# A change to a kernel

A Trainium2 kernel in Tile for eight cores. Each change is traced through the code before it is run; then its result is given, and at the end why.

## The inputs

From the reference program:

~~~python
D_MODEL = 1024
BATCH = 1
SEQ = 512
DEPTH = 2
CHUNK = 64
N_META = 16
Q_BLOCK = 128
PAD = Q_BLOCK - N_META
N_A_LAYERS = DEPTH // 2
N_B_LAYERS = DEPTH - N_A_LAYERS
RMS_EPS = 1e-6
GN_EPS = 1e-5
ROPE_THETA = 10000.0
MASK_VALUE = -1e30
RET_HEADS = 4
RET_QK_DIM = D_MODEL // RET_HEADS
RET_V_DIM = 2 * D_MODEL // RET_HEADS
RET_IN = 2 * RET_HEADS * RET_QK_DIM + 2 * RET_HEADS * RET_V_DIM
MLA_HEADS = 8
MLA_NOPE = 128
MLA_ROPE = 64
MLA_V = 128
MLA_Q_RANK = 768
MLA_KV_RANK = 512
FFN_HIDDEN = ((8 * D_MODEL + 3 * 256 - 1) // (3 * 256)) * 256
kernel_name = "yoco_retention_mla_meta_chunk_causal_trunk"
_drawn_inputs = setup_float32
def setup_float32(seed: int = 0) -> dict:
    key = jax.random.key(0)
    ks = jax.random.split(key, 24)
    f32 = jnp.float32
    res = (2 * DEPTH) ** -0.5
    def w(k, shape, fan_in, scale=1.0):
        return jax.random.normal(k, shape, f32) * (fan_in ** -0.5) * scale
    def gain(k, shape):
        return 1.0 + 0.02 * jax.random.normal(k, shape, f32)
    return {
        "x": jax.random.normal(ks[0], (BATCH, SEQ, D_MODEL), f32),
        "meta": jax.random.normal(ks[1], (N_META, D_MODEL), f32),
        "norm_mix_g": gain(ks[2], (DEPTH, D_MODEL)),
        "norm_ffn_g": gain(ks[3], (DEPTH, D_MODEL)),
        "ret_w_in": w(ks[4], (N_A_LAYERS, D_MODEL, RET_IN), D_MODEL),
        "ret_gn_g": gain(ks[5], (N_A_LAYERS, RET_HEADS * RET_V_DIM)),
        "ret_w_o": w(ks[6], (N_A_LAYERS, RET_HEADS * RET_V_DIM, D_MODEL), RET_HEADS * RET_V_DIM, res),
        "mla_norm_kv_g": gain(ks[7], (D_MODEL,)),
        "mla_w_kv_a": w(ks[8], (D_MODEL, MLA_KV_RANK + MLA_ROPE), D_MODEL),
        "mla_kv_a_norm_g": gain(ks[9], (MLA_KV_RANK,)),
        "mla_w_kv_b": w(ks[10], (MLA_KV_RANK, MLA_HEADS * (MLA_NOPE + MLA_V)), MLA_KV_RANK),
        "mla_w_q_a": w(ks[11], (N_B_LAYERS, D_MODEL, MLA_Q_RANK), D_MODEL),
        "mla_q_a_norm_g": gain(ks[12], (N_B_LAYERS, MLA_Q_RANK)),
        "mla_w_q_b": w(ks[13], (N_B_LAYERS, MLA_Q_RANK, MLA_HEADS * (MLA_NOPE + MLA_ROPE)), MLA_Q_RANK),
        "mla_w_o": w(ks[14], (N_B_LAYERS, MLA_HEADS * MLA_V, D_MODEL), MLA_HEADS * MLA_V, res),
        "ffn_w1": w(ks[15], (DEPTH, D_MODEL, FFN_HIDDEN), D_MODEL),
        "ffn_w3": w(ks[16], (DEPTH, D_MODEL, FFN_HIDDEN), D_MODEL),
        "ffn_w2": w(ks[17], (DEPTH, FFN_HIDDEN, D_MODEL), FFN_HIDDEN, res),
        "final_g": gain(ks[18], (D_MODEL,)),
    }
def setup_float32(seed=0):
    import zlib
    import numpy as np
    out = dict(_drawn_inputs(seed))
    spreads = {}
    factors = {'norm_mix_g': 4.311,
     'norm_ffn_g': 5.255,
     'ret_gn_g': 8.0,
     'mla_norm_kv_g': 8.0,
     'mla_kv_a_norm_g': 8.0,
     'mla_q_a_norm_g': 8.0,
     'final_g': 2.907}
    for name, (base, spread) in spreads.items():
        noise = np.random.default_rng([zlib.crc32(name.encode()), seed]).standard_normal(out[name].shape)
        drawn = base * np.exp(spread * noise) if base else spread * noise
        out[name] = __import__('jax').numpy.asarray(drawn.astype(out[name].dtype))
    for name, factor in factors.items():
        out[name] = (out[name] * factor).astype(out[name].dtype)
    return out
def setup_inputs():
    return {k: jnp.asarray(v).astype(jnp.bfloat16) for k, v in setup_float32(0).items()}
~~~

## The kernel

This version passes the check below. Parts that the changes do not touch are left out, as marked.

~~~python
import math
from contextlib import ExitStack
import numpy as np
import concourse.bass as bass
from concourse import mybir
from concourse.replica_groups import get_cc_xor_peer_info
G8 = [list(range(8))]
ALL = ("core_a", "core_b", "hbm")
F32 = mybir.dt.float32
F16 = mybir.dt.float16
BF = mybir.dt.bfloat16
I32 = mybir.dt.int32
AF = mybir.ActivationFunctionType
ALU = mybir.AluOpType
AX = mybir.AxisListType
SYNC = mybir.DependencyInfo(mybir.DependencyClass.Sync, mybir.DependencyReason.DATA)
def input_shard_spec():
    return {
        "ffn_w1": (None, None, ALL),
        "ffn_w3": (None, None, ALL),
        "ffn_w2": (None, ALL, None),
        "mla_w_kv_b": (None, ALL),
        "mla_w_q_b": (None, None, ALL),
        "mla_w_o": (None, ALL, None),
        "ret_gn_g": (None, ALL),
        "ret_w_o": (None, ALL, None),
    }
def _tables():
    def rope(dim):
        inv = (1.0 / (np.float32(10000.0) ** (np.arange(0, dim, 2, dtype=np.float32) / np.float32(dim)))).astype(np.float32)
        ang = np.arange(528, dtype=np.float32)[:, None] * inv[None, :]
        return np.cos(ang).astype(np.float32).T, np.sin(ang).astype(np.float32).T
# ... lines 33 to 53 left out
def kernel(tc, ins, outs):
    nc = tc.nc
    out = outs[0]
    t_ret, t_mla, t_own, t_dec, t_decm = [
        nc.inline_tensor(a, name=n) for a, n in zip(_tables(), ["t_ret", "t_mla", "t_own", "t_dec", "t_decm"])
    ]
    t_id = nc.inline_tensor(np.eye(128, dtype=np.float16), name="t_id")
    with ExitStack() as stack:
# ... lines 62 to 65 left out
        ET = mybir.EngineType
        stack.enter_context(tc.manual_schedule(engines={ET.PE, ET.DVE, ET.Activation, ET.Pool, ET.SP}))
        def T(shape, dt, name):
            return sb.tile(shape, dt, name=name)
        def W(shape, dt, tag, bufs=1):
            return wk.tile(shape, dt, name=tag, tag=tag, bufs=bufs)
        clk = {e: 4200.0 for e in ("pe", "dve", "act", "pool", "dma")}
        recs, touched, avail, ring = {}, {}, {}, {"mm": [], "tp": []}
        def span(ap):
            name, off, pat = ap.tensor.name, ap.offset, ap.ap
            if not isinstance(off, int):
                return name, 0, 1 << 30
            es = 4 if ap.dtype in (F32, I32) else 2
            lo = off % pat[0][0] if pat[0][0] else off
            return name, lo * es, (lo + sum((c - 1) * st for st, c in pat[1:]) + 1) * es
        def ready(ap):
            name, lo, hi = span(ap)
            return max([t for a, b, t in recs.get(name, ()) if a < hi and b > lo], default=0.0)
        def wrote(ap, t):
            name, lo, hi = span(ap)
            recs[name] = [x for x in recs.get(name, ()) if x[0] < lo or x[1] > hi] + [(lo, hi, t)]
            touched[name] = max(touched.get(name, 0.0), t)
        def is_ap(x):
            return hasattr(x, "ap") and hasattr(x, "tensor")
        def issue(eng, out_, ins_, cost, lat):
            t = max([clk[eng], avail.get(out_.tensor.name, 0.0)] + [ready(a) for a in ins_]) + cost
            clk[eng] = t
            for a in ins_:
                touched[a.tensor.name] = max(touched.get(a.tensor.name, 0.0), t)
            wrote(out_, t + lat)
            return t
        class Queue:
            def __init__(self, eng, obj):
                self.eng, self.obj = eng, obj
# ... lines 100 to 119 left out
        V, S, G = Queue("dve", nc.vector), Queue("act", nc.scalar), Queue("pool", nc.gpsimd)
        def psum_tile(pool, shape, dt, tag, bufs):
            t = pool.tile(shape, dt, tag=tag, name=tag)
            nm = t[:].tensor.name
            ring[tag].append(nm)
            if len(ring[tag]) > bufs:
                avail[nm] = touched.get(ring[tag][-1 - bufs], 0.0)
            return t
        def mm_ps(dt=F32):
            return psum_tile(pm, [128, 512 if dt == F32 else 1024], dt, "mm", 6)
        def tp_ps(dt=F16):
            return psum_tile(pt, [128, 1024], dt, "tp", 2)
        turn = {"a": 0}
        def pick(cols):
            turn["a"] = 1 - turn["a"]
            return "a" if turn["a"] else "d"
        def evict(out_, in_, cols=256):
            if pick(cols) == "a":
                S.copy(out_, in_)
            else:
                V.tensor_copy(out=out_, in_=in_)
        def evict_scaled(out_, in_, scale, cols=256):
            if pick(cols) == "a":
                S.activation(out_, in_, AF.Copy, scale=scale)
            else:
                V.tensor_scalar(out=out_, in0=in_, scalar1=scale, scalar2=None, op0=ALU.mult)
        last_mm = [None]
        def matmul(out_, lhsT, rhs, start, stop):
            cols = 1
            for c in out_.shape[1:]:
                cols *= c
            issue("pe", out_, [lhsT, rhs], max(28.0, cols / 1.95) * (4 if lhsT.dtype == F32 else 1), 200.0)
            last_mm[0] = nc.tensor.matmul(out_, lhsT=lhsT, rhs=rhs, start=start, stop=stop)
        def transpose(out_, in_, ident):
            issue("pe", out_, [in_, ident], max(30.0, out_.shape[-1] / 1.95) * (2 if in_.dtype == F32 else 1), 200.0)
            last_mm[0] = nc.tensor.transpose(out_, in_, ident)
        wz = T([128, 512], BF, "wz")
        V.memset(wz[:], 0.0)
        def warm(n, cols=512):
            ps = mm_ps()
            clk["pe"] = max(clk["pe"], avail.get(ps[:].tensor.name, 0.0))
            for _ in range(n):
                nc.tensor.matmul(ps[:, 0:cols], lhsT=wz[:, 0:128], rhs=wz[:, 0:cols], start=True, stop=True)
# ... lines 163 to 165 left out
        done = set()
        def load(o_, i_, ns):
            d = nc.sync.dma_start(out=o_, in_=i_)
            if last_mm[0] is not None:
                tc.add_manual_dep(d.ins, last_mm[0].ins.name, SYNC, reason="load pacing")
            clk["dma"] = max(clk["dma"], clk["pe"] + 1300) + ns
            wrote(o_, clk["dma"] + 900)
        def pump(now):
            if not pending and len(ffw) == 1 and {"ffn00", "ffn01"} <= done:
                ffw.append(load_ffn(1))
            while pending and now >= dma_at[0] and (pending[0][3] is None or pending[0][3] in done):
                o_, i_, ns, _ = pending.pop(0)
                load(o_, i_, ns)
                dma_at[0] = max(dma_at[0], now) + (1.15 if now < 45000 else 2.5) * ns
        def flush():
            while pending:
                load(*pending.pop(0)[0:3])
        class Wait:
            def __init__(self, hi=False, cond=None, stage=False, on=()):
                self.hi, self.cond, self.stage, self.on = hi, cond, stage, [a if is_ap(a) else a[:] for a in on]
        GO = Wait()
# ... lines 187 to 210 left out
        NO = [34, 32]
# ... lines 212 to 223 left out
        def sent(out_ap, ins_, nbytes):
            t = issue("pool", out_ap, ins_, 60.0, 0.0)
            clk["dma"] = max(clk["dma"], t + 500) + max(50.0, nbytes / 362.0)
            wrote(out_ap, clk["dma"] + 450)
        def exchange(out_ap, in_ap, **kw):
            s = cc.sems[slot[0]]
            slot[0] += 1
            es = 4 if in_ap.dtype == F32 else 2
            sent(out_ap, [in_ap], math.prod(in_ap.shape) * es * (8 if "repeat" in kw else 1))
            inc = cc.remote_dma_broadcast_einops(out_ap, in_ap, remote_sem=s, **kw)
            cc.wait_inc(s, inc, acquire=[out_ap])
        def pair_swap(buf):
            s = cc.sems[slot[0]]
            slot[0] += 1
            sent(buf[:], [buf[:]], 128 * 2 * buf.shape[2])
            for arm in tc.SwitchCoreId([ET.Pool], n=128):
                peer = get_cc_xor_peer_info(arm.logical, 1, node_id_4=arm.node_id_4)
                mine = buf[:, arm.logical % 2, :]
                cc.remote_dma(mine, mine, remote_sem=s, pid=peer.peer_pid, routing_id=peer.peer_routing_id, dma_engine_mask=peer.peer_dma_mask)
            cc.wait_inc(s, 16, acquire=[buf[:]])
        dma = nc.sync.dma_start
        x = ins["x"][0]
        xt = [W([128, 1024], BF, "src%d%d" % (i // 2, i % 2)) for i in range(4)]
        xm = T([16, 1024], BF, "xm")
        idh = T([128, 128], F16, "idh")
        GR = {}
# ... lines 250 to 260 left out
        ]:
            GR[nm] = (row, n)
            gsrc.append((g_all[row : row + n, :], ap))
            row += n
        ng = row
# ... lines 266 to 270 left out
        S.dma_start(out=idh[:], in_=t_id[:, :])
        dma(out=xt[0][:], in_=x[0:128, :])
        S.dma_start(out=xm[:], in_=ins["meta"][:, :])
        dma(out=xt[1][:], in_=x[128:256, :])
        pid = nc.sync.partition_id()
        hd = pid // 2
        w_in = ins["ret_w_in"][0]
        def W_load(name, ap, kt, cols, step=8):
            step = min(step, kt)
            t = T([128, kt, cols], BF, name)
            v = ap.rearrange("(k p) c -> p k c", p=128)
            for k in range(0, kt, step):
                dma(out=t[:, k : k + step, :], in_=v[:, k : k + step, :])
            return t
        wqk = W_load("wqk", w_in[:, bass.ds((pid % 2) * 1024 + hd * 256, 256)], 8, 256, 4)
        dma(out=xt[2][:], in_=x[256:384, :])
        dma(out=xt[3][:], in_=x[384:512, :])
        rcs = T([128, 2, 528], F16, "rcs")
        dma(out=rcs[:], in_=t_ret[:, :, :])
        wv = W_load("wv", w_in[:, bass.ds(pid * 256 + 2048, 256)], 8, 256)
        dec = T([128, 512], F32, "dec")
        dma(out=dec[:], in_=t_dec[bass.ds(pid, 1), :, :].rearrange("o p c -> (o p) c"))
        decm = T([16, 528], F32, "decm")
        dma(out=decm[:], in_=t_decm[bass.ds(pid, 1), :, :].rearrange("o p c -> (o p) c"))
        for o_, i_ in gsrc:
            nc.gpsimd.dma_start(out=o_, in_=i_)
        wg = W_load("wg", w_in[:, bass.ds(pid * 256 + 4096, 256)], 8, 256)
        wro = W_load("wro", ins["ret_w_o"][0], 2, 1024)
        xo = T([66, 1024], BF, "xo")
        dma(out=xo[0:32, :], in_=x[bass.ds(pid * 32, 32), :])
        dma(out=xo[32:34, :], in_=ins["meta"][bass.ds(pid * 2, 2), :])
        dma(out=xo[34:66, :], in_=x[bass.ds(pid * 32 + 256, 32), :])
        own_cs = T([128, 66], F32, "own_cs")
        dma(out=own_cs[:], in_=t_own[bass.ds(pid, 1), :, :].rearrange("o p c -> (o p) c"))
        def later(out_, in_, nbytes, need=None):
            pending.append((out_, in_, nbytes / 330.0, need))
        def later_w(name, ap, kt, cols, alloc=None, step=2, pool=sb, at=None):
            if at is None:
                t = pool.tile([128, kt, alloc or cols], BF, name=name)
            else:
                t = flat[at[0]][:, at[1] : at[1] + kt * (alloc or cols)].rearrange("p (k c) -> p k c", k=kt)
            v = ap.rearrange("(k p) c -> p k c", p=128)
            for k in range(0, kt, step):
                later(t[:, k : k + step, 0:cols], v[:, k : k + step, :], 256.0 * step * cols)
            return t
        def load_ffn(l):
            a = later_w("w1", ins["ffn_w1"][l], 8, 352, step=2, pool=wk)
            b = later_w("w3", ins["ffn_w3"][l], 8, 352, step=2, pool=wk)
            c = W([128, 3, 1024], BF, "w2")
            for k in range(2):
                later(c[:, k, :], ins["ffn_w2"][l, 128 * k : 128 * k + 128, :], 262144.0)
            later(c[0:96, 2, :], ins["ffn_w2"][l, 256:352, :], 196608.0)
            return a, b, c
        ffw.append(load_ffn(0))
        for _ in range(4):
            o_, i_, _, _ = pending.pop(0)
            dma(out=o_, in_=i_)
        wkva = later_w("wkva", ins["mla_w_kv_a"], 8, 576, 640, at=(1, 0))
        wqa = later_w("wqa", ins["mla_w_q_a"][0], 8, 768, step=1, at=(0, 0))
# ... lines 330 to 337 left out
        ones_b = T([128, 128], BF, "ones_b")
        idf = T([128, 128], F32, "idf")
        ones_f = T([128, 128], F32, "ones_f")
        ma = T([1, 128], BF, "ma")
        mb = T([1, 64], BF, "mb")
# ... lines 343 to 345 left out
        V.memset(mhalf[:], -0.5)
        V.memset(ones_f[:], 1.0)
        S.activation(junk_a[0:1, 0:1], ones_f[0:1, 0:1], AF.Silu)
        for s in ss:
# ... lines 350 to 356 left out
        V.tensor_copy(out=idb[:], in_=idh[:])
        V.tensor_copy(out=idf[:], in_=idh[:])
        gT = T([128, 64], F32, "gT")
        gT0 = T([128, 8], F32, "gT0")
        def g_of(nm):
            a, n = GR[nm]
            return gT[:, a : a + n]
# ... lines 364 to 378 left out
        def bc_mid(ap2, k):
            return ap2.unsqueeze(1).to_broadcast([128, k, ap2.shape[1]])
        def bc_last(ap2, n):
            return ap2.unsqueeze(2).to_broadcast([128, ap2.shape[1], n])
        NT = [272, 256]
        coff = [0, 272]
        A2A_NS, A2A_GAP, STAT_NS = 1900.0, 900.0, 2000.0
        def tok_tiles(half):
            return [(0, 128), (1, 128), (4, 16)] if half == 0 else [(2, 128), (3, 128)]
        def tcol(i):
            return 256 if i == 4 else 128 * (i % 2)
        hT = [T([128, 8, 34], F32, "hT0"), T([128, 8, 32], F32, "hT1")]
        hnT = [T([128, 8, n], F16, "hnT%d" % n) for n in NT]
# ... lines 392 to 395 left out
        KT = T([128, 528], F16, "KT")
        KR = T([64, 528], F16, "KR")
        VV = T([128, 5, 128], F16, "VV")
# ... lines 399 to 401 left out
        def col_sums(ps, o, sq):
            kt, n = sq.shape[1], sq.shape[2]
            for k in range(kt):
                matmul(ps[:, o : o + n], ones_b[:], sq[:, k, :], k == 0, k == kt - 1)
        def mean_rstd(half, sq, dim):
            n = sq.shape[2]
            v = W([128, n], F32, "ms%d" % half)
            ps = mm_ps()
            col_sums(ps, 0, sq)
            V.tensor_scalar(out=v[:], in0=ps[:, 0:n], scalar1=1.0 / dim, scalar2=1e-6, op0=ALU.mult, op1=ALU.add)
            return newton_rsqrt(v[:], n, "%d" % half)
        def pre_gain(dst, h, g):
            V.tensor_tensor(out=dst, in0=h, in1=bc_last(g, h.shape[2]), op=ALU.mult)
        def view8(t, w):
            if len(t.shape) == 3:
                t = t[:].rearrange("p r c -> p (r c)")
            return t[:, 0 : 8 * w].rearrange("p (r c) -> p r c", r=8)
        def absorb(half, n, parts, consume):
# ... lines 420 to 434 left out
            return sq
        def apply(dst, t, rstd):
            V.tensor_tensor(out=dst, in0=t[:], in1=bc_mid(rstd, t.shape[1]), op=ALU.mult)
        def out_proj(half, n, nk, lhs, rhs):
            N = 8 * n
            per = 512 // N
            parts = []
            for c in range(2):
                src = W([128, 8, 4, n], F16, "src%d%d" % (half, c))
                for i, d in enumerate(range(4 * c, 4 * c + 4, per)):
                    ps = mm_ps()
                    for e in range(per):
                        for k in range(nk):
# ... lines 448 to 450 left out
                    if nk > 1 or half == 0:
                        S.copy(o_, pv)
                    else:
                        V.tensor_copy(out=o_, in_=pv)
                    if d + per < 4 * c + 4:
                        yield Wait(hi=nk < 3)
                dst = view8(a2a[half][c], 4 * n)
                exchange(dst, src[:].rearrange("p s d t -> p s (d t)"), rearrange="R p S c -> S p R c")
                parts.append(dst)
                if c == 0:
                    yield Wait(hi=nk < 3)
            yield Wait(hi=True, stage=True, on=[parts[0]])
            return parts
        def norm_gather(half, n, gname, red):
            g = g_of(gname)
            X = []
            def consume(c, h, cs):
                hn = W([128, 4, n], F16, "hn%d%d" % (half, c))
                pre_gain(hn[:], h, g[:, cs])
                def send():
                    dst = view8(hg[half][c], 4 * n)
                    exchange(dst, hn[:].rearrange("p d t -> p (d t)"), repeat="R p f -> S p R f")
                    X.append(dst.rearrange("p r (d t) -> p r d t", t=n))
                return hn, send
            sq = yield from absorb(half, n, red, consume)
            yield Wait(hi=True, on=[sq])
            rstd = mean_rstd(half, sq, 1024.0)
            yield Wait(hi=True, on=[rstd])
            rd = view8(rg[half], n)
            exchange(rd, rstd[:], repeat="R p f -> S p R f")
            yield Wait(stage=True, on=[hg[half][0][:, 0 : 32 * n], hg[half][1][:, 0 : 32 * n]])
            return (lambda k: X[k // 4][:, :, k % 4, :]), rd
        xst = [None, None]
        def prep(half, fill=()):
            n = NT[half]
            tiles = tok_tiles(half)
            fill = list(fill)
            for d in range(8):
                if d in (2, 4) and fill:
                    fill.pop(0)()
                tp = tp_ps(BF) if d % 2 else mm_ps(BF)
                for ti, (i, p) in enumerate(tiles):
                    src = xm if i == 4 else xt[i]
                    transpose(tp[:, tcol(i) : tcol(i) + p], src[:, 128 * d : 128 * d + 128], idb[0:p, 0:p])
                if d % 2:
                    S.activation(hnT[half][:, d, :], tp[:, 0:n], AF.Copy, scale=gT0[:, d : d + 1])
                else:
                    V.tensor_scalar(out=hnT[half][:, d, :], in0=tp[:, 0:n], scalar1=gT0[:, d : d + 1], scalar2=None, op0=ALU.mult)
        def x_square(half, ti, eng):
            i, p = tok_tiles(half)[ti]
            src = xm[:] if i == 4 else xt[i][:]
            s = ss[half][0:p, ti : ti + 1]
            if eng == "a":
                S.activation(junk_a[0:p, :], src, AF.Square, accum_out=s)
            else:
                V.scalar_tensor_tensor(out=junk_d[0:p, :], in0=src, scalar=1.0, in1=src, op0=ALU.mult, op1=ALU.mult, accum_out=s)
        def x_rstd(half):
            tiles = tok_tiles(half)
            nt = len(tiles)
            s = ss[half]
            V.tensor_scalar(out=s[:], in0=s[:], scalar1=1.0 / 1024, scalar2=1e-6, op0=ALU.mult, op1=ALU.add)
            xst[half] = newton_rsqrt(s[:], nt, "x%d" % half), T([128, nt, 128], F16, "dgx%d" % half)
        def x_diag(half):
            rs, dgs = xst[half]
            for ti, (i, p) in enumerate(tok_tiles(half)):
                V.tensor_scalar(out=dgs[0:p, ti, 0:p], in0=idh[0:p, 0:p], scalar1=rs[0:p, ti : ti + 1], scalar2=None, op0=ALU.mult)
        def tables(half, dgs):
            n = NT[half]
            ps = mm_ps()
            for ti, (i, p) in enumerate(tok_tiles(half)):
                matmul(ps[:, tcol(i) : tcol(i) + p], ones_b[0:p, :], dgs[0:p, ti, 0:p], True, True)
            tab = T([128, 2, n], F16, "tab%d" % half)
            V.tensor_tensor(out=tab[:], in0=rcs[:, :, coff[half] : coff[half] + n], in1=bc_mid(ps[:, 0:n], 2), op=ALU.mult)
            return tab
        def vproj(half, ti):
            i, p = tok_tiles(half)[ti]
            ps = mm_ps()
            for k in range(8):
                matmul(ps[0:p, 0:256], hnT[half][:, k, tcol(i) : tcol(i) + p], wv[:, k, :], k == 0, k == 7)
            return ps
        def v_evict(half, ti, ps):
            i, p = tok_tiles(half)[ti]
            S.activation(Vt[0:p, i, :], ps[0:p, 0:256], AF.Copy, scale=xst[half][0][0:p, ti : ti + 1])
        def qk_proj(half):
            n = NT[half]
            raw = W([128, 2, n], F16, "raw%d" % half, 2)
            for m in range(2):
                ps = mm_ps()
                for k in range(8):
                    matmul(ps[:, 0:n], wqk[:, k, 128 * m : 128 * m + 128], hnT[half][:, k, :], k == 0, k == 7)
                S.copy(raw[:, m, :], ps[:, 0:n])
            return raw
        def rope_send(half, raw):
            n = NT[half]
            tab = tables(half, xst[half][1])
            cos, sin = tab[:, 0, :], tab[:, 1, :]
            t = W([128, 4, n], F16, "rt%d" % half)
            own = [qk[half][:, bass.ds(vpar, 1), a * n : a * n + n].rearrange("p o t -> p (o t)") for a in range(2)]
            V.tensor_tensor(out=t[:, 0, :], in0=raw[:, 0, :], in1=cos, op=ALU.mult)
            V.tensor_tensor(out=t[:, 1, :], in0=raw[:, 1, :], in1=sin, op=ALU.mult)
            V.tensor_tensor(out=t[:, 2, :], in0=raw[:, 0, :], in1=sin, op=ALU.mult)
            V.tensor_tensor(out=t[:, 3, :], in0=raw[:, 1, :], in1=cos, op=ALU.mult)
            V.tensor_tensor(out=own[0], in0=t[:, 0, :], in1=t[:, 1, :], op=ALU.subtract)
            V.tensor_tensor(out=own[1], in0=t[:, 2, :], in1=t[:, 3, :], op=ALU.add)
            pair_swap(qk[half])
        def gate(half, ti):
            i, p = tok_tiles(half)[ti]
            ps = mm_ps()
            for k in range(8):
                matmul(ps[0:p, 0:256], hnT[half][:, k, tcol(i) : tcol(i) + p], wg[:, k, :], k == 0, k == 7)
            S.activation(sg[0:p, i, :], ps[0:p, 0:256], AF.Silu, scale=xst[half][0][0:p, ti : ti + 1])
        def start():
            tp = tp_ps(BF)
            transpose(tp[:, 0:8], g_mix0[:], idb[0:8, 0:8])
            V.tensor_copy(out=gT0[:], in_=tp[:, 0:8])
            x_square(0, 0, "a")
            prep(0)
            x_square(0, 1, "d")
            x_square(0, 2, "a")
            x_square(1, 1, "d")
            raw = qk_proj(0)
            x_rstd(0)
            vps = []
            prep(1, [lambda: x_diag(0), lambda: vps.append(vproj(0, 0))])
            rope_send(0, raw)
            x_square(1, 0, "a")
            raw = qk_proj(1)
            x_rstd(1)
            load_now(2)
            v_evict(0, 0, vps[0])
            v_evict(0, 1, vproj(0, 1))
            x_diag(1)
            rope_send(1, raw)
            load_now(2)
            v_evict(0, 2, vproj(0, 2))
            load_now(2)
            gate(0, 0)
        def load_now(n):
            for _ in range(n):
                load(*pending.pop(0)[0:3])
        def finish_start():
            tp = tp_ps(BF)
            transpose(tp[:, 0:ng], g_all[0:ng, :], idb[0:ng, 0:ng])
            V.tensor_copy(out=gT[:, 0:ng], in_=tp[:, 0:ng])
            tpx = tp_ps(BF)
            for d in range(8):
                transpose(tpx[:, 66 * d : 66 * d + 66], xo[:, 128 * d : 128 * d + 128], idb[0:66, 0:66])
            tv = tpx[:, 0:528].rearrange("p (d t) -> p d t", t=66)
            S.copy(hT[0][:], tv[:, :, 0:34])
            S.copy(hT[1][:], tv[:, :, 34:66])
        def retention(half):
            n = NT[half]
            tiles = tok_tiles(half)
            if half:
                yield Wait(cond=lambda: "core0" in done)
                for ti in range(2):
                    v_evict(1, ti, vproj(1, ti))
                    yield GO
                gate(1, 0)
                yield GO
                gate(1, 1)
                finish_start()
                yield GO
            yield Wait(hi=True, on=[qk[half]])
            osg = W([128, 3, 256], F16, "fa%d" % half)
            q0 = 256 * half
            scs = {}
            ps = mm_ps()
            for k in range(2):
                matmul(ps[0:16, 0:n], kT[0][:, k, 256:272], qT[half][:, k, :], k == 0, k == 1)
            scm = T([16, n], F16, "scm%d" % half)
            V.tensor_tensor(out=scm[:], in0=ps[0:16, 0:n], in1=decm[:, coff[half] : coff[half] + n], op=ALU.mult)
            for j in range(2 * half + 2):
                lo = max(128 * j, q0)
                w = q0 + 256 - lo
                ps = mm_ps()
                for k in range(2):
                    matmul(ps[:, 0:w], kT[j // 2][:, k, 128 * (j % 2) : 128 * (j % 2) + 128], qT[half][:, k, lo - q0 : 256], k == 0, k == 1)
                s = T([128, w], F16, "sc%d_%d" % (half, j))
                V.tensor_tensor(out=s[:], in0=ps[:, 0:w], in1=dec[:, lo - 128 * j : lo - 128 * j + w], op=ALU.mult)
                scs[j] = (s, lo)
                yield GO
            ops = []
            if half == 0:
                gate(0, 1)
            yield Wait(hi=half == 0, on=[s, Vt])
            for ti, (i, p) in enumerate(tiles):
                ps = mm_ps()
                last = i == 4
                matmul(ps[0:p, 0:256], scm[:, tcol(i) : tcol(i) + p], Vt[0:16, 4, :], True, last)
                if not last:
                    for j in range(i + 1):
                        s, lo = scs[j]
                        matmul(ps[:, 0:256], s[:, 128 * i - lo : 128 * i - lo + 128], Vt[:, j, :], False, j == i)
                bs = W([128, 6], F32, "bs%d" % half, 3)
                ops.append(ps)
                V.bn_stats(out=bs[0:p, :], in_=ps[0:p, 0:256])
                V.bn_aggr(out=st[half][0:p, 2 * ti : 2 * ti + 2], in_=bs[0:p, :])
                if half or ti:
                    yield GO
            exchange(st_all[half][:], st[half][:], repeat="R p f -> S p R f")
            if half == 0:
                gate(0, 2)
            for ti, (i, p) in enumerate(tiles):
                V.tensor_tensor(out=osg[0:p, ti, :], in0=ops[ti][0:p, 0:256], in1=sg[0:p, i, :], op=ALU.mult)
            done.add("core%d" % half)
            yield Wait(hi=True, on=[st_all[half]])
            nt = len(tiles)
            s0 = st_all[half][:, bass.ds(vpb, 1), :].rearrange("p a (t b) -> p (a t) b", b=2)
            s1 = st_all[half][:, bass.ds(vpb + 1, 1), :].rearrange("p a (t b) -> p (a t) b", b=2)
            nmu, df, va = W([128, nt], F32, "mu%d" % half), W([128, nt], F32, "df%d" % half), W([128, nt], F32, "va%d" % half)
            sm = W([128, nt, 2], F32, "smv%d" % half)
            V.tensor_tensor(out=df[:], in0=s0[:, :, 0], in1=s1[:, :, 0], op=ALU.subtract)
            V.tensor_tensor(out=sm[:], in0=s0, in1=s1, op=ALU.add)
            V.scalar_tensor_tensor(out=df[:], in0=df[:], scalar=0.25, in1=df[:], op0=ALU.mult, op1=ALU.mult)
            V.tensor_scalar(out=nmu[:], in0=sm[:, :, 0], scalar1=-0.5, scalar2=None, op0=ALU.mult)
            V.scalar_tensor_tensor(out=va[:], in0=sm[:, :, 1], scalar=0.5, in1=df[:], op0=ALU.mult, op1=ALU.add)
            V.tensor_scalar(out=va[:], in0=va[:], scalar1=1e-5, scalar2=None, op0=ALU.add)
            gr = newton_rsqrt(va[:], nt, "g%d" % half)
            yield Wait(hi=True, on=[gr])
            actT = T([128, 2, 8, NO[half]], F16, "actT%d" % half)
            gg = g_of("gn")
            ng_ = W([128, nt], F32, "ngn%d" % half)
            G.tensor_tensor(out=ng_[:], in0=nmu[:], in1=gr[:], op=ALU.mult)
            dg = W([128, nt, 2, 128], F16, "gnd%d" % half)
            for ti, (i, p) in enumerate(tiles):
                V.tensor_scalar(out=dg[0:p, ti, 0, 0:p], in0=idh[0:p, 0:p], scalar1=gr[0:p, ti : ti + 1], scalar2=None, op0=ALU.mult)
                S.activation(dg[0:p, ti, 1, 0:p], idh[0:p, 0:p], AF.Copy, scale=ng_[0:p, ti : ti + 1])
            yield Wait(hi=True, on=[dg, osg])
            ps = mm_ps()
            pe = mm_ps() if half == 0 else None
            for v in range(2):
                for ti, (i, p) in enumerate(tiles):
                    o_ = pe[:, 16 * v : 16 * v + 16] if i == 4 else ps[:, 256 * v + tcol(i) : 256 * v + tcol(i) + p]
                    matmul(o_, osg[0:p, ti, 128 * v : 128 * v + 128], dg[0:p, ti, 0, 0:p], True, False)
# ... lines 686 to 688 left out
            if half == 0:
                for v in range(2):
                    evict_scaled(actT[:, v, :, 32:34], pe[:, 16 * v : 16 * v + 16].rearrange("p (r t) -> p r t", t=2), gg[:, v : v + 1])
            yield Wait(hi=True, on=[actT])
            return (yield from out_proj(half, NO[half], 2, lambda k, d: wro[:, k, 128 * d : 128 * d + 128], lambda k: actT[:, k, :, :]))
        def ffn(half, n, l, X):
            yield Wait(cond=lambda: len(ffw) > l)
            X, R = X
            w1, w3, w2 = ffw[l]
            N = 8 * n
            a = W([128, 3, N], F16, "fa%d" % half)
            ft = W([128, 6, N], F16, "ft%d" % half)
            for m in range(3):
                c = 128 if m < 2 else 96
                u1, u3 = mm_ps(), mm_ps()
                for k in range(8):
                    matmul(u1[0:c, 0:N], w1[:, k, 128 * m : 128 * m + c], X(k), k == 0, k == 7)
# ... lines 706 to 727 left out
        def partner_cols():
            flush()
            G.tensor_copy(out=wkva[:, :, 576:608], in_=wkva[:, :, 544:576])
            G.tensor_copy(out=wkva[:, :, 608:640], in_=wkva[:, :, 512:544])
            G.tensor_copy(out=wqb[:, :, 192:224], in_=wqb[:, :, 160:192])
            G.tensor_copy(out=wqb[:, :, 224:256], in_=wqb[:, :, 128:160])
        def mla_a(half, red):
            n = NO[half]
            hq, hk = W([128, 8, n], F16, "hq%d" % half), W([128, 8, n], F16, "hk%d" % half)
            def consume(c, h, cs):
                pre_gain(hk[:, cs, :], h, g_of("kv")[:, cs])
                pre_gain(hq[:, cs, :], h, g_of("mix1")[:, cs])
            sq = yield from absorb(half, n, red, consume)
            yield Wait(hi=True, on=[sq, hk])
            pm3 = mm_ps()
            col_sums(pm3, 0, sq)
            pk = mm_ps()
            for m in range(5):
                for k in range(8):
# ... lines 747 to 753 left out
            S.activation(s4[:], pkv[:, 0:4, :], AF.Square)
            pq = mm_ps()
            for m in range(6):
                if m == 3:
# ... lines 758 to 773 left out
            V.tensor_tensor(out=kr[:], in0=t1[:], in1=t2[:], op=ALU.add)
            yield Wait(hi=True, on=[s4, s6])
            col_sums(pm3, n, s4)
            col_sums(pm3, 2 * n, s6)
            for z, dim in ((1, 512.0), (2, 768.0)):
                V.scalar_tensor_tensor(out=v[:, z * n : z * n + n], in0=pm3[:, z * n : z * n + n], scalar=1.0 / dim, in1=e0[:], op0=ALU.mult, op1=ALU.add)
            rr = W([64, n], F32, "rr%d" % half)
            newton_rsqrt(v[:], 3 * n, "a%d" % half, outs=[(kx[:, 0:2, :].rearrange("p a t -> p (a t)"), n, 3 * n)])
            y, a = nrt["a%d" % half]
            V.scalar_tensor_tensor(out=rr[:], in0=a[0:64, 0:n], scalar=1.5, in1=y[0:64, 0:n], op0=ALU.add, op1=ALU.mult)
            V.tensor_tensor(out=kx[0:64, 2, :], in0=kr[:], in1=rr[:], op=ALU.mult)
            yield Wait(hi=True, on=[kx])
            exchange(rg[half][:], kx[:].rearrange("p m t -> p (m t)"), repeat="R p f -> S p R f")
            yield Wait(hi=True, on=[gat[half]])
            return half
        scale = 192.0 ** -0.5
        scale_f = T([1, 1], F32, "scale_f")
        V.memset(scale_f[:], scale)
        rkey = T([128, 5], F32, "rkey")
        def mla_attn(half, C):
            n = NO[half]
            x0 = 16 + 256 * half
            C = gat[half][:].rearrange("p r (m t) -> p r m t", t=n)
            R2 = rg[half][:].rearrange("p r (m t) -> p r m t", t=n)
            cv = W([128, 4, NT[half]], F16, "rt%d" % half)
            for k in range(4):
                evict(cv[:, k, 0:256].rearrange("p (r t) -> p r t", t=32), C[:, :, 6 + k, 0:32], 130)
            if half == 0:
                S.copy(cv[:, :, 256:272].rearrange("p k (r t) -> p k r t", t=2), C[:, :, 6:10, 32:34].rearrange("p r k t -> p k r t"))
            qn, qr = T([128, 256], F16, "qn%d" % half), T([64, 256], F16, "qr%d" % half)
            p0, p1 = mm_ps(), mm_ps()
            for j, ps in ((1, p1), (0, p0)):
                for k in range(6):
# ... lines 807 to 810 left out
            V.tensor_tensor(out=t2[:], in0=p1[64:128, 0:256], in1=tab[64:128], op=ALU.mult)
            S.copy(qn[:], p0[:, 0:256])
            V.tensor_tensor(out=qr[:], in0=t1[:], in1=t2[:], op=ALU.add)
            ps = mm_ps()
            for k in range(4):
                matmul(ps[:, 0 : 8 * n], wkvb[:, k, 0:128], C[:, :, 6 + k, :], k == 0, k == 3)
            tiles = tok_tiles(half)
            yield Wait(hi=True, on=[cv])
            pvv = mm_ps()
            for ti, (i, p) in enumerate(tiles):
                for k in range(4):
                    matmul(pvv[0:p, 128 * ti : 128 * ti + 128], cv[:, k, tcol(i) : tcol(i) + p], wkvb[:, k, 128:256], k == 0, k == 3)
            S.copy(VV[:, 2 * half : 2 * half + 2, :], pvv[:, 0:256].rearrange("p (a c) -> p a c", c=128))
            if half == 0:
                S.copy(VV[0:16, 4, :], pvv[0:16, 256:384])
            yield Wait(hi=True, stage=True, on=[rg[half]])
            def v3(ap):
                return ap.rearrange("p (r t) -> p r t", t=32)
            pv = ps[:, 0 : 8 * n].rearrange("p (r t) -> p r t", t=n)
            V.tensor_tensor(out=v3(KT[:, x0 : x0 + 256]), in0=pv[:, :, 0:32], in1=R2[:, :, 0, 0:32], op=ALU.mult)
            if half == 0:
                V.tensor_tensor(out=KT[:, 0:16].rearrange("p (r t) -> p r t", t=2), in0=pv[:, :, 32:34], in1=R2[:, :, 0, 32:34], op=ALU.mult)
                S.copy(KR[:, 0:16].rearrange("p (r t) -> p r t", t=2), R2[0:64, :, 2, 32:34])
            S.copy(v3(KR[:, x0 : x0 + 256]), R2[0:64, :, 2, 0:32])
            rv = W([128, 2], F32, "rv%d" % half)
            rk = W([1, 2, 272], F32, "rk%d" % half)
            S.copy(rk[:, :, 0:256].rearrange("p z (r t) -> p z r t", t=32), R2[0:1, :, 0:2, 0:32].rearrange("p r z t -> p z r t"))
            if half == 0:
                S.copy(rk[:, 0, 256:272].rearrange("p (r t) -> p r t", t=2), R2[0:1, :, 0, 32:34])
            done.add("kt%d" % half)
            yield Wait(hi=True, cond=lambda: "kt0" in done, on=[KT[:, x0 : x0 + 256], KR[:, x0 : x0 + 256], qr, qn])
            oT = T([128, 256], F16, "oT%d" % half)
            es, dgs = [], []
            info = []
            for tt in range(2):
                Tq = 2 * half + tt
                nk = 16 + 128 * (Tq + 1)
                segs = [(0, nk)] if nk <= 512 else [(0, 264), (264, 528)]
                qs = slice(128 * tt, 128 * tt + 128)
                mx, nm, sm, rc = [W([128, 2], F32, "%s%d%d" % (z, half, tt)) for z in ("mx", "nm", "sm", "rc")]
                sps = []
                for si, (a, b) in enumerate(segs):
                    ps = mm_ps()
                    last = b == nk
                    matmul(ps[:, 0 : b - a], qn[:, qs], KT[:, a:b], True, False)
                    matmul(ps[:, 0 : b - a], qr[:, qs], KR[:, a:b], False, not last)
                    if last:
                        matmul(ps[:, nk - 64 - a : nk - a], ma[:], mb[:], False, True)
                    V.tensor_reduce(out=mx[:, si : si + 1], in_=ps[:, 0 : b - a], axis=AX.X, op=ALU.max)
                    sps.append(ps)
                if len(segs) == 2:
                    V.tensor_tensor(out=mx[:, 0:1], in0=mx[:, 0:1], in1=mx[:, 1:2], op=ALU.max)
                if tt == 0:
                    pr = mm_ps()
                    for q in range(2):
                        matmul(pr[:, q : q + 1], rk[:, 1, 128 * q : 128 * q + 128], scale_f[:], True, True)
                        matmul(pr[:, 2 + q : 3 + q], rk[:, 0, 128 * q : 128 * q + 128], ones_f[0:1, 0:1], True, True)
                    if half == 0:
                        matmul(pr[0:16, 4:5], rk[:, 0, 256:272], ones_f[0:1, 0:1], True, True)
                    S.copy(rv[:], pr[:, 0:2])
                    S.copy(rkey[:, 2 * half : 2 * half + 2], pr[:, 2:4])
                    if half == 0:
                        S.copy(rkey[0:16, 4:5], pr[0:16, 4:5])
                V.tensor_scalar(out=nm[:, 0:1], in0=mx[:, 0:1], scalar1=rv[:, tt : tt + 1], scalar2=-1.0, op0=ALU.mult, op1=ALU.mult)
                e = W([128, 528], F16, "%s%d" % (("e", "fa")[tt], half))
                info.append((segs, sps, nm, sm, rc, e))
            for tt, (segs, sps, nm, sm, rc, e) in enumerate(info):
                for si, (a, b) in enumerate(segs):
                    S.activation(e[:, a:b], sps[si][:, 0 : b - a], AF.Exp, bias=nm[:, 0:1], scale=rv[:, tt : tt + 1], accum_out=sm[:, si : si + 1])
                es.append(e)
            done.add("kv%d" % half)
            yield Wait(hi=True, cond=lambda: "kv0" in done, on=es)
            for tt, (segs, sps, nm, sm, rc, e) in enumerate(info):
                if len(segs) == 2:
                    V.tensor_tensor(out=sm[:, 0:1], in0=sm[:, 0:1], in1=sm[:, 1:2], op=ALU.add)
                V.reciprocal(out=rc[:, 0:1], in_=sm[:, 0:1])
                dg = W([128, 128], F16, "dg%d%d" % (half, tt))
                V.tensor_scalar(out=dg[:], in0=idh[:], scalar1=rc[:, 0:1], scalar2=None, op0=ALU.mult)
                dgs.append(dg)
            yield Wait(hi=True, on=dgs)
            eTs = []
            for tt in range(2):
                Tq = 2 * half + tt
                e, dg = es[tt], dgs[tt]
                eT = W([128, 5, 128], F16, "raw%d" % half, 2)
                ps = mm_ps()
                for j in range(Tq + 1):
                    matmul(ps[:, 128 * j : 128 * j + 128], e[:, 16 + 128 * j : 144 + 128 * j], dg[:], True, True)
                pe = mm_ps()
                matmul(pe[0:16, 0:128], e[:, 0:16], dg[:], True, True)
                V.tensor_tensor(out=eT[:, 0 : Tq + 1, :], in0=ps[:, 0 : 128 * (Tq + 1)].rearrange("p (j q) -> p j q", q=128), in1=bc_last(rkey[:, 0 : Tq + 1], 128), op=ALU.mult)
                S.activation(eT[0:16, 4, :], pe[0:16, 0:128], AF.Copy, scale=rkey[0:16, 4:5])
                eTs.append(eT)
                yield Wait(hi=True, on=[] if tt == 0 else eTs)
            for tt in range(2):
                Tq = 2 * half + tt
                eT = eTs[tt]
                po = mm_ps()
                matmul(po[:, 0:128], VV[0:16, 4, :], eT[0:16, 4, :], True, False)
                for j in range(Tq + 1):
                    matmul(po[:, 0:128], VV[:, j, :], eT[:, j, :], False, j == Tq)
                S.copy(oT[:, 128 * tt : 128 * tt + 128], po[:, 0:128])
            if half:
                S.activation(junk_a[0:1, 0:1], ones_f[0:1, 0:1], AF.Silu)
            yield Wait(hi=True, on=[oT])
            return (yield from out_proj(half, 32, 1, lambda k, d: wo[:, 128 * d : 128 * d + 128], lambda k: oT[:]))
        def final(half, red):
            t = W([128, 8, 32], F32, "na%d0" % half)
            tps = [mm_ps(), mm_ps()]
            def consume(c, h, cs):
                pre_gain(t[:, cs, :], h, g_of("fin")[:, cs])
            sq = yield from absorb(half, 32, red, consume)
            yield Wait(hi=True, on=[sq])
            pst = mm_ps()
            for k in range(8):
                matmul(pst[0:32, 0:1], sq[:, k, :], ones_b[:, 0:1], k == 0, k == 7)
            v = W([32, 1], F32, "fv%d" % half)
            V.tensor_scalar(out=v[:], in0=pst[0:32, 0:1], scalar1=1.0 / 1024, scalar2=1e-6, op0=ALU.mult, op1=ALU.add)
            for d in range(8):
                transpose(tps[d // 4][0:32, 128 * (d % 4) : 128 * (d % 4) + 128], t[:, d, :], idf[:])
            rf = newton_rsqrt(v[:], 1, "f%d" % half, 32)
            yo = W([32, 1024], BF, "junka" if half else "junkd")
# ... lines 933 to 938 left out
        def program(half):
            red = yield from retention(half)
            X = yield from norm_gather(half, NO[half], "ffn0", red)
            red = yield from ffn(half, NO[half], 0, X)
            C = yield from mla_a(half, red)
            red = yield from mla_attn(half, C)
            X = yield from norm_gather(half, 32, "ffn1", red)
            red = yield from ffn(half, 32, 1, X)
            yield from final(half, red)
# ... lines 948 to 951 left out
~~~

## The check

Each version is built for the chip and then run in the instruction-level simulator with its race detector on. The run must end, and the outputs must be finite and agree with the reference within bounds. A version can fail by a data race, a semaphore race, a deadlock, NaN or inf, wrong values, a read of memory that it has not written, or a refusal by the build. The simulator fills memory that was never written with NaN and refuses most reads of bytes that still belong to an earlier tile. Tile gives a tile its slot at its first write; tiles of one tag take their slots in the order in which the code first writes them, while other ready work may be reordered; a deadlock over slots is found when the kernel is built.

## Change 1, to the kernel above

~~~diff
--- before.py
+++ after.py
@@ -283,18 +283,18 @@
                 dma(out=t[:, k : k + step, :], in_=v[:, k : k + step, :])
             return t
         wqk = W_load("wqk", w_in[:, bass.ds((pid % 2) * 1024 + hd * 256, 256)], 8, 256, 4)
+        wv = W_load("wv", w_in[:, bass.ds(pid * 256 + 2048, 256)], 8, 256, 4)
+        rcs = T([128, 2, 528], F16, "rcs")
+        dma(out=rcs[:], in_=t_ret[:, :, :])
+        wg = W_load("wg", w_in[:, bass.ds(pid * 256 + 4096, 256)], 8, 256)
         dma(out=xt[2][:], in_=x[256:384, :])
         dma(out=xt[3][:], in_=x[384:512, :])
-        rcs = T([128, 2, 528], F16, "rcs")
-        dma(out=rcs[:], in_=t_ret[:, :, :])
-        wv = W_load("wv", w_in[:, bass.ds(pid * 256 + 2048, 256)], 8, 256)
         dec = T([128, 512], F32, "dec")
         dma(out=dec[:], in_=t_dec[bass.ds(pid, 1), :, :].rearrange("o p c -> (o p) c"))
         decm = T([16, 528], F32, "decm")
         dma(out=decm[:], in_=t_decm[bass.ds(pid, 1), :, :].rearrange("o p c -> (o p) c"))
         for o_, i_ in gsrc:
             nc.gpsimd.dma_start(out=o_, in_=i_)
-        wg = W_load("wg", w_in[:, bass.ds(pid * 256 + 4096, 256)], 8, 256)
         wro = W_load("wro", ins["ret_w_o"][0], 2, 1024)
         xo = T([66, 1024], BF, "xo")
         dma(out=xo[0:32, :], in_=x[bass.ds(pid * 32, 32), :])
@@ -481,15 +481,11 @@
             yield Wait(stage=True, on=[hg[half][0][:, 0 : 32 * n], hg[half][1][:, 0 : 32 * n]])
             return (lambda k: X[k // 4][:, :, k % 4, :]), rd
         xst = [None, None]
-        def prep(half, fill=()):
+        def prep(half, ds):
             n = NT[half]
-            tiles = tok_tiles(half)
-            fill = list(fill)
-            for d in range(8):
-                if d in (2, 4) and fill:
-                    fill.pop(0)()
+            for d in ds:
                 tp = tp_ps(BF) if d % 2 else mm_ps(BF)
-                for ti, (i, p) in enumerate(tiles):
+                for i, p in tok_tiles(half):
                     src = xm if i == 4 else xt[i]
                     transpose(tp[:, tcol(i) : tcol(i) + p], src[:, 128 * d : 128 * d + 128], idb[0:p, 0:p])
                 if d % 2:
@@ -531,15 +527,12 @@
         def v_evict(half, ti, ps):
             i, p = tok_tiles(half)[ti]
             S.activation(Vt[0:p, i, :], ps[0:p, 0:256], AF.Copy, scale=xst[half][0][0:p, ti : ti + 1])
-        def qk_proj(half):
+        def qk_proj(half, raw, m):
             n = NT[half]
-            raw = W([128, 2, n], F16, "raw%d" % half, 2)
-            for m in range(2):
-                ps = mm_ps()
-                for k in range(8):
-                    matmul(ps[:, 0:n], wqk[:, k, 128 * m : 128 * m + 128], hnT[half][:, k, :], k == 0, k == 7)
-                S.copy(raw[:, m, :], ps[:, 0:n])
-            return raw
+            ps = mm_ps()
+            for k in range(8):
+                matmul(ps[:, 0:n], wqk[:, k, 128 * m : 128 * m + 128], hnT[half][:, k, :], k == 0, k == 7)
+            S.copy(raw[:, m, :], ps[:, 0:n])
         def rope_send(half, raw):
             n = NT[half]
             tab = tables(half, xst[half][1])
@@ -564,23 +557,18 @@
             transpose(tp[:, 0:8], g_mix0[:], idb[0:8, 0:8])
             V.tensor_copy(out=gT0[:], in_=tp[:, 0:8])
             x_square(0, 0, "a")
-            prep(0)
+            prep(0, range(8))
             x_square(0, 1, "d")
             x_square(0, 2, "a")
-            x_square(1, 1, "d")
-            raw = qk_proj(0)
             x_rstd(0)
-            vps = []
-            prep(1, [lambda: x_diag(0), lambda: vps.append(vproj(0, 0))])
+            raw = W([128, 2, NT[0]], F16, "raw0", 2)
+            qk_proj(0, raw, 0)
+            qk_proj(0, raw, 1)
+            v0 = vproj(0, 0)
+            x_diag(0)
             rope_send(0, raw)
-            x_square(1, 0, "a")
-            raw = qk_proj(1)
-            x_rstd(1)
-            load_now(2)
-            v_evict(0, 0, vps[0])
+            v_evict(0, 0, v0)
             v_evict(0, 1, vproj(0, 1))
-            x_diag(1)
-            rope_send(1, raw)
             load_now(2)
             v_evict(0, 2, vproj(0, 2))
             load_now(2)
@@ -602,14 +590,27 @@
             n = NT[half]
             tiles = tok_tiles(half)
             if half:
-                yield Wait(cond=lambda: "core0" in done)
+                raw = W([128, 2, n], F16, "raw1", 2)
+                for d in range(0, 8, 2):
+                    prep(1, (d, d + 1))
+                    yield GO
+                x_square(1, 0, "a")
+                x_square(1, 1, "d")
+                yield Wait(on=[hnT[1]])
+                for m in range(2):
+                    qk_proj(1, raw, m)
+                    yield GO
+                x_rstd(1)
+                yield Wait(on=[xst[1][0]])
+                x_diag(1)
+                yield Wait(on=[xst[1][1]])
+                rope_send(1, raw)
                 for ti in range(2):
                     v_evict(1, ti, vproj(1, ti))
                     yield GO
                 gate(1, 0)
                 yield GO
                 gate(1, 1)
-                finish_start()
                 yield GO
             yield Wait(hi=True, on=[qk[half]])
             osg = W([128, 3, 256], F16, "fa%d" % half)
@@ -651,6 +652,7 @@
             exchange(st_all[half][:], st[half][:], repeat="R p f -> S p R f")
             if half == 0:
                 gate(0, 2)
+                finish_start()
             for ti, (i, p) in enumerate(tiles):
                 V.tensor_tensor(out=osg[0:p, ti, :], in0=ops[ti][0:p, 0:256], in1=sg[0:p, i, :], op=ALU.mult)
             done.add("core%d" % half)
@@ -787,8 +789,7 @@
             yield Wait(hi=True, on=[gat[half]])
             return half
         scale = 192.0 ** -0.5
-        scale_f = T([1, 1], F32, "scale_f")
-        V.memset(scale_f[:], scale)
+        junk_f = W([128, 128], F32, "junk_f")
         rkey = T([128, 5], F32, "rkey")
         def mla_attn(half, C):
             n = NO[half]
@@ -833,10 +834,10 @@
                 S.copy(KR[:, 0:16].rearrange("p (r t) -> p r t", t=2), R2[0:64, :, 2, 32:34])
             S.copy(v3(KR[:, x0 : x0 + 256]), R2[0:64, :, 2, 0:32])
             rv = W([128, 2], F32, "rv%d" % half)
-            rk = W([1, 2, 272], F32, "rk%d" % half)
-            S.copy(rk[:, :, 0:256].rearrange("p z (r t) -> p z r t", t=32), R2[0:1, :, 0:2, 0:32].rearrange("p r z t -> p z r t"))
-            if half == 0:
-                S.copy(rk[:, 0, 256:272].rearrange("p (r t) -> p r t", t=2), R2[0:1, :, 0, 32:34])
+            def token_scale(dst, z, r0, sc):
+                V.scalar_tensor_tensor(out=junk_f[:].rearrange("p (r t) -> p r t", t=32), in0=R2[:, r0 : r0 + 4, z, 0:32], scalar=sc, in1=idf[:].rearrange("p (r t) -> p r t", t=32), op0=ALU.mult, op1=ALU.mult, accum_out=dst)
+            for tt in range(2):
+                token_scale(rv[:, tt : tt + 1], 1, 4 * tt, scale)
             done.add("kt%d" % half)
             yield Wait(hi=True, cond=lambda: "kt0" in done, on=[KT[:, x0 : x0 + 256], KR[:, x0 : x0 + 256], qr, qn])
             oT = T([128, 256], F16, "oT%d" % half)
@@ -860,17 +861,6 @@
                     sps.append(ps)
                 if len(segs) == 2:
                     V.tensor_tensor(out=mx[:, 0:1], in0=mx[:, 0:1], in1=mx[:, 1:2], op=ALU.max)
-                if tt == 0:
-                    pr = mm_ps()
-                    for q in range(2):
-                        matmul(pr[:, q : q + 1], rk[:, 1, 128 * q : 128 * q + 128], scale_f[:], True, True)
-                        matmul(pr[:, 2 + q : 3 + q], rk[:, 0, 128 * q : 128 * q + 128], ones_f[0:1, 0:1], True, True)
-                    if half == 0:
-                        matmul(pr[0:16, 4:5], rk[:, 0, 256:272], ones_f[0:1, 0:1], True, True)
-                    S.copy(rv[:], pr[:, 0:2])
-                    S.copy(rkey[:, 2 * half : 2 * half + 2], pr[:, 2:4])
-                    if half == 0:
-                        S.copy(rkey[0:16, 4:5], pr[0:16, 4:5])
                 V.tensor_scalar(out=nm[:, 0:1], in0=mx[:, 0:1], scalar1=rv[:, tt : tt + 1], scalar2=-1.0, op0=ALU.mult, op1=ALU.mult)
                 e = W([128, 528], F16, "%s%d" % (("e", "fa")[tt], half))
                 info.append((segs, sps, nm, sm, rc, e))
@@ -878,6 +868,10 @@
                 for si, (a, b) in enumerate(segs):
                     S.activation(e[:, a:b], sps[si][:, 0 : b - a], AF.Exp, bias=nm[:, 0:1], scale=rv[:, tt : tt + 1], accum_out=sm[:, si : si + 1])
                 es.append(e)
+            for tt in range(2):
+                token_scale(rkey[:, 2 * half + tt : 2 * half + tt + 1], 0, 4 * tt, 1.0)
+            if half == 0:
+                V.scalar_tensor_tensor(out=junk_f[0:16, 0:16].rearrange("p (r t) -> p r t", t=2), in0=R2[0:16, :, 0, 32:34], scalar=1.0, in1=idf[0:16, 0:16].rearrange("p (r t) -> p r t", t=2), op0=ALU.mult, op1=ALU.mult, accum_out=rkey[0:16, 4:5])
             done.add("kv%d" % half)
             yield Wait(hi=True, cond=lambda: "kv0" in done, on=es)
             for tt, (segs, sps, nm, sm, rc, e) in enumerate(info):
~~~

### Trace

1. Hunks in order.
 - Loads: `wv` (now in steps of 4), `rcs` and `wg` move ahead of `xt[2]`, `xt[3]`. Names and shapes stay.
 - `prep(half, ds)` loses its fill hooks and takes a list of d.
 - `qk_proj` takes `raw` and one m; the caller allocates `raw0`/`raw1` (tag of 2 buffers).
 - `start()` keeps half 0 only; one `load_now(2)` goes.
 - `retention(1)` loses the `core0` wait and gains prep, squares, projection, rstd, diag and `rope_send` for half 1.
 - `finish_start()` moves into `retention(0)`, after `gate(0, 2)`.
 - `scale_f` goes; `junk_f` [128,128] F32 comes in.
 - `rk`, the tiny matmuls into `pr` and their copies go; `token_scale` writes `rv` and `rkey` on the Vector engine.

2. Loads. `prep(1, ...)` reads `xt[2]`, `xt[3]`. Both DMAs are still issued on SP before `start()`, and each tile keeps its tag (`src10`, `src11`). The next user of those tags is `out_proj(1, ...)`, later in the same generator than prep and `x_square`, so no live bytes are taken. `xm` and `xt[0:2]` serve half 0 only.

3. Half 0 in `start()`. The columns of `ss[0]` are written by `x_square(0,0)`, `(0,1)`, `(0,2)`, all before `x_rstd(0)`. `raw` is written for m=0 and m=1 before `rope_send(0, raw)`, and `x_diag(0)` fills `dgx0` before `tables` reads it. `v_evict(0, 0, v0)` comes after `xst[0]` is set. Does a caller still use the old signatures? `prep` and `qk_proj` are called only in `start()` and the new block of `retention`, both updated.

4. Half 1 in `retention(1)`. Trips d=0, 2, 4, 6 prepare pairs (0,1) to (6,7), so all eight planes of `hnT[1]` are written before `qk_proj(1, raw, 0)`. Squares of tiles 0 and 1 precede `x_rstd(1)`; `x_diag(1)` precedes `rope_send`; then `vproj`, `v_evict` and gates for i=2, 3. `Vt` rows and `kT[1]` are thus produced before the score loop j=0..3. Rows i=0, 1, 4 of `Vt` come from `start()`, wholly earlier; `kT[0]` hangs on `pair_swap(qk[0])`, issued in `start()`.

5. Did the `core0` wait protect anything? It went together with `finish_start`, which writes `gT` and `hT`. The first printed reader of `gT` beyond `gT0` is `gg = g_of("gn")` in `retention(0)`, now after `finish_start()` in the same generator. Half 1 can reach its own `g_of("gn")` before `gT` is written in code order only if it outruns `finish_start`. Half 1 has at least eight extra yields before its scores, and half 0 has about two score yields, one wait on `s` and `Vt`, and two GO yields. The `drive` loop is left out; with half 0 ahead and high priority on its waits, half 1 overtaking is implausible, though the printed lines alone do not exclude it.

6. PSUM slots: can interleaving starve tag "mm" with 6 buffers? `ops` holds three tiles from the per-tile matmuls until the `osg` multiplies, with two yields in between (after ti=1 and ti=2), then `gate(0, 2)` needs one more. A step of half 1 allocates one mm tile in a prep pair or projection. The largest step is `rope_send` plus `vproj`: two, the first read by `tab`, the second by `v_evict`. These transient tiles have readers already in code before the yield. With three held, three slots remain for transients and for `gate(0, 2)`, whose reader is the Silu that follows. A strict ring would be different: after `ops[0]`, the seventh tile would wait for `ops[0]`, and its release follows `gate(0, 2)` on PE. With steps of one tile each the total is 3+1+1+1 = 6, which still fits; with a two-tile step it is 7. Slots come from a free pool at first write, so a transient slot is returned before `ops[0]` is needed. This closes on the pool, with a small residue. `finish_start` uses only tag "tp" (2 buffers, two tiles, each read at once).

7. Semaphores. `pair_swap` and `exchange` take `cc.sems[slot[0]]` in trace order. The order of `pair_swap(qk[1])` and the `st_all[0]` exchange may now change, but every core runs the one traced program, so indices agree. The number of exchanges is unchanged, each with its own slot. `qk[1]` is remotely written once. The `load` pacing depends on an already issued matmul, so fewer `load_now` calls only leave entries for `pump` or `flush`. What `flat` overlays is left out; Tile tracks accesses in traced order.

8. `token_scale` values. `R2[:, r0 : r0 + 4, z, 0:32]` is [128,4,32], 128 tokens. Multiplied by `idf` viewed as [128,4,32] and summed, partition p keeps token p of the group. This needs the rstd on every partition: `newton_rsqrt` writes `kx[:, 0:2, :]` from ones-matmul sums, alike on all 128 partitions. z=1 with `scale` matches the old `rk[:, 1]` times `scale_f`; z=0 with 1.0 matches the old key column. tt=0 takes r 0..3 and tt=1 takes r 4..7, as the old 128q slices did. Meta: `R2[0:16, :, 0, 32:34]` is [16,8,2] against `idf[0:16, 0:16]`; 8 ranks by 2 gives token 2r+t, the old order.

9. Legality and space. `scalar_tensor_tensor` with `accum_out` is the form `x_square` uses. Both inputs start at partition 0, so the Trainium skill's vector-engine rule on two SBUF inputs starting in different quadrants is met. `idf` is written by `V.tensor_copy(out=idf[:], in_=idh[:])` well before. `rv` and `rkey` are not zeroed first; the skill describes the accumulator output as a separate read placed at its destination, so it overwrites. `junk_f` costs 512 bytes, less than the two `rk` tags it replaces (2176 bytes each).

10. Readers of the new values. `rv` is written before `nm` and the Exp; `rkey` before the `eT` multiply. Half 1 reads columns 0, 1 and 4 after `kv0`, which half 0 adds after writing them. Does a late `rkey` read of `rg[half]` race a peer's next write? That write is `exchange(rd, ...)` in the following `norm_gather`, after `absorb` of `out_proj` data from every core, and this core's data depends on `eT`, hence on `rkey`. It is ordered. For `rv` the same path runs through `nm` and Exp.

11. Weighing. No certain fault was found. The riskiest new access is the late read of `rg` for `rkey`, closed by the chain `rkey` to `eT` to `out_proj` exchange. Residual risks are the unseen scheduler with the removed `core0` wait, and the held `ops` tiles. A pass is forecast.

Verdict before the run: it passes the check (chance of passing: 77 in 100).

### Result

The version passed the check.

## Why change 1 passed

A near version read memory that it had not written, or went out of bounds:

~~~text
concourse.bass_interp.WorkerFailure: Worker process crashed during simulation: 1 (exit code 1), 2 (exit code 1), 3 (exit code 1), 4 (exit code 1), 5 (exit code 1), 6 (exit code 1), 7 (exit code 1), 8 (exit code 1)
Worker 1 raised RuntimeError: Attempt to read data for sbuf tensor gT_204 (id: 52) accessed memory that's uninitialized
(The other workers' errors are in this exception's `raised`, and on stderr.)
~~~

From that version to this one:

~~~diff
--- before.py
+++ after.py
@@ -612,5 +612,4 @@
                 yield GO
                 gate(1, 1)
-                finish_start()
                 yield GO
             yield Wait(hi=True, on=[qk[half]])
@@ -654,4 +653,5 @@
             if half == 0:
                 gate(0, 2)
+                finish_start()
             for ti, (i, p) in enumerate(tiles):
                 V.tensor_tensor(out=osg[0:p, ti, :], in0=ops[ti][0:p, 0:256], in1=sg[0:p, i, :], op=ALU.mult)
~~~

The easiest place to break is `gT`. Half 0 reads it after the group statistics, through `gg = g_of("gn")` and `evict_scaled(..., gg[:, v : v + 1])`. Its one printed writer is `finish_start()`, with `V.tensor_copy(out=gT[:, 0:ng], in_=tp[:, 0:ng])`.

In the passing kernel, half 1 called `finish_start()` behind `Wait(cond=lambda: "core0" in done)`, after only two `v_evict` trips and two gates. Half 0 meanwhile still had its waits on `st_all`, `gr` and `dg` ahead of its read. The loop that interleaves the halves is not printed, but that kernel's pass shows that the write was traced before the read.

The change removes that wait and puts half 1's whole prep, projection, rope and pair swap in front. The near version kept `finish_start()` at the end of that longer block. Its run stopped with "sbuf tensor gT_204 ... accessed memory that's uninitialized". The message does not name the reader. Half 1's printed reads of `gT` all follow its own `finish_start()` there, so the reader was in half 0, whose first printed read is the gain `gg`, traced before half 1 reached the writer.

This version calls `finish_start()` in half 0 itself, after `gate(0, 2)` and before `done.add("core0")`. One generator runs in its own order, so half 0's read always follows the write. For half 1, no printed line forces the order; its long lead-in and the passing run support it. The rule that a read needs an earlier write comes from the check and the message.

On a chip. No chip run of this version is shown, and a pass in the simulator leaves that open.

The trace in hindsight. Step 5 decided it: `finish_start()` now sits "in the same generator" ahead of half 0's `gg`.

Step 5 is false in one count: "about two score yields, one wait on `s` and `Vt`, and two GO yields" makes five; half 0 also yields at `Wait(hi=True, on=[qk[half]])`, so six precede `finish_start()`.

Step 5 rested on `drive`, left out, for half 1 not overtaking; step 6 rested on a guess at which "mm" tiles interleave; step 10 leaned on `absorb`, partly left out.

The result settles these doubts for the built schedule: no read of unwritten `gT`, no slot deadlock, no race reported. The final weighing named the late `rg` read as riskiest, while the near run shows `gT` was the tighter spot.

To carry over. When a change removes a wait between two interleaved generators or lengthens one of them, check each buffer that one writes and the other reads, and whether the write is still traced before the first read.
